# A change to a kernel

A Trainium2 kernel in raw Bass. Each change is traced through the code before it is run; then its result is given, and at the end why.

## The inputs

From the reference program:

~~~python
D_MODEL = 1024
BATCH = 1
SEQ = 256
DEPTH = 2
N_A = DEPTH // 2
N_B = DEPTH - N_A
S5_GROUP = 16
S5_WIDTH = D_MODEL
S5_GROUPS = S5_WIDTH // S5_GROUP
S5_STATE = 64
HEAD_DIM = 64
N_HEADS = D_MODEL // HEAD_DIM
N_KV_HEADS = 4
Q_PER_KV = N_HEADS // N_KV_HEADS
WINDOW = 128
ATTN_BLOCK = 128
ROPE_THETA = 10000.0
PEER_HEADS = 8
PEER_KEY_DIM = 128
PEER_HALF = PEER_KEY_DIM // 2
PEER_N_KEYS = 128
PEER_N_EXPERTS = PEER_N_KEYS * PEER_N_KEYS
PEER_TOPK = 16
PEER_TOKEN_BLOCK = 128
N_COND = 6 * DEPTH + 4
RMS_EPS = 1e-6
NEG_INF = -1e30
kernel_name = "yoco_s5_swa_sink_peer_adaln"
_drawn_inputs = setup_inputs
def setup_inputs(seed: int = 0) -> dict:
    key = jax.random.key(seed)
    ks = jax.random.split(key, 32)
    f32 = jnp.float32
    B, S, D = BATCH, SEQ, D_MODEL
    def nrm(k, shape, s):
        return jax.random.normal(k, shape, f32) * s
    G, P, C = S5_GROUPS, S5_STATE, S5_GROUP
    n = jnp.arange(P, dtype=f32)
    return {
        "x": nrm(ks[0], (B, S, D), 1.0),
        "c": nrm(ks[1], (B, D), 1.0),
        "positions": jnp.broadcast_to(jnp.arange(S, dtype=jnp.int32)[None, :], (B, S)),
        "w_cond": nrm(ks[2], (D, N_COND * D), 0.5 * D ** -0.5),
        "b_cond": nrm(ks[3], (N_COND * D,), 0.02),
        "norm_mix": 1.0 + nrm(ks[4], (DEPTH, D), 0.02),
        "norm_ffn": 1.0 + nrm(ks[5], (DEPTH, D), 0.02),
        "s5_w_in": nrm(ks[6], (N_A, D, S5_WIDTH), D ** -0.5),
        "s5_a_re": -0.5 + nrm(ks[7], (N_A, G, P), 0.01),
        "s5_a_im": math.pi * n + nrm(ks[8], (N_A, G, P), 0.01),
        "s5_log_dt": jax.random.uniform(ks[9], (N_A, G), f32, math.log(1e-3), math.log(1e-1)),
        "s5_b_re": nrm(ks[10], (N_A, G, P, C), (2 * C) ** -0.5),
        "s5_b_im": nrm(ks[11], (N_A, G, P, C), (2 * C) ** -0.5),
        "s5_c_re": nrm(ks[12], (N_A, G, C, P), P ** -0.5),
        "s5_c_im": nrm(ks[13], (N_A, G, C, P), P ** -0.5),
        "s5_d": nrm(ks[14], (N_A, G, C), 1.0),
        "s5_w_glu": nrm(ks[15], (N_A, S5_WIDTH, S5_WIDTH), S5_WIDTH ** -0.5),
        "s5_b_glu": nrm(ks[16], (N_A, S5_WIDTH), 0.02),
        "s5_w_out": nrm(ks[17], (N_A, S5_WIDTH, D), S5_WIDTH ** -0.5),
        "kv_norm": 1.0 + nrm(ks[18], (D,), 0.02),
        "w_kv": nrm(ks[19], (D, 2 * N_KV_HEADS * HEAD_DIM), D ** -0.5),
        "attn_w_q": nrm(ks[20], (N_B, D, N_HEADS * HEAD_DIM), D ** -0.5),
        "attn_sinks": nrm(ks[21], (N_B, N_HEADS), 0.5),
        "attn_w_o": nrm(ks[22], (N_B, N_HEADS * HEAD_DIM, D), (N_HEADS * HEAD_DIM) ** -0.5),
        "peer_w_q": nrm(ks[23], (DEPTH, D, PEER_HEADS * PEER_KEY_DIM), D ** -0.5),
        "peer_sub_keys": nrm(ks[24], (DEPTH, PEER_HEADS, 2, PEER_N_KEYS, PEER_HALF), PEER_HALF ** -0.5),
        "peer_u": nrm(ks[25], (DEPTH, PEER_N_EXPERTS, D), D ** -0.5),
        "peer_v": nrm(ks[26], (DEPTH, PEER_N_EXPERTS, D), 1.0),
        "final_norm": 1.0 + nrm(ks[27], (D,), 0.02),
    }
def setup_inputs(seed=0):
    import zlib
    import numpy as np
    out = dict(_drawn_inputs(seed))
    spreads = {}
    factors = {'norm_mix': 3.529,
     's5_a_re': 22.349,
     's5_b_glu': 5.266,
     'kv_norm': 7.239,
     'attn_sinks': 64.0,
     'final_norm': 9.979}
    for name, (base, spread) in spreads.items():
        noise = np.random.default_rng([zlib.crc32(name.encode()), seed]).standard_normal(out[name].shape)
        drawn = base * np.exp(spread * noise) if base else spread * noise
        out[name] = jnp.asarray(drawn.astype(out[name].dtype))
    for name, factor in factors.items():
        out[name] = (out[name] * factor).astype(out[name].dtype)
    return out
~~~

## The kernel

This version passes the check below. Parts that the changes do not touch are left out, as marked.

~~~python
from contextlib import ExitStack
import concourse.bass as bass
from concourse import mybir
import numpy as np
F32 = mybir.dt.float32
F32R = mybir.dt.float32r
BF16 = mybir.dt.bfloat16
I32 = mybir.dt.int32
U32 = mybir.dt.uint32
ALU = mybir.AluOpType
ACT = mybir.ActivationFunctionType
AX = mybir.AxisListType
P = 128
D = 1024
KC = D // P
T = 256
TB = T // P
EB = 128
HALF = EB // 2
HEADS = 8
TOPK = 16
PAIRS = 32
SLOTS = 4
STRIDE = 8
TWO_PI = 6.283185307179586
MAGIC = 12582912.0
MAGIC15 = 12582912.0 / 32768.0
# ... lines 28 to 41 left out
def positions_in_stream():
    at, n, plain, split = {}, 0, 0, 0
    for name, count, is_split in STREAM:
        at[name] = (n, plain, split)
# ... lines 46 to 49 left out
AT = positions_in_stream()
class Steps:
    def __init__(self, eng, sem):
        self.eng, self.sem, self.n = eng, sem, 0
# ... lines 54 to 56 left out
    def sync(self):
        self.eng.wait_ge(self.sem, self.n)
def rounds(eng, n, body):
    body(0, True, False)
    with eng.Fori(1, n - 1) as r:
        body(r, False, False)
    body(n - 1, False, True)
def build(nc, x_t, c_row_d, b_cond, norms, ident_d, iota_d, time_d, w_cond0, w_cond, w_in, w_glu, w_out,
# ... lines 65 to 67 left out
    with ctx:
        def sb(name, shape, dt=F32, c=ctx):
            return c.enter_context(nc.sbuf_tensor(name, shape, dt))
        def sem(name):
            return ctx.enter_context(nc.semaphore(name))
        xT = sb("xT", [P, KC, T])
        ident = sb("ident", [P, P])
        ones = sb("ones", [P, P])
        zeros = sb("zeros", [P, P])
        iota = sb("iota", [P, P])
        cond = sb("cond", [P, P])
        bcond = sb("bcond", [P, P])
        norm_sb = sb("norm_sb", [P, 6, KC])
        gs = sb("gs", [P, 6, KC])
        c_row = sb("c_row", [P, D])
        cring = sb("cring", [P, 2, D])
        eps_sb = sb("eps_sb", [P, 2])
        big = sb("big", [P, EB * T])
        ring = sb("ring", [P, SLOTS, KC, P])
        HB = big[:, :].rearrange("p (i t) -> p i t", t=T)
        def area(at, *shape, dt=None):
            n = 1
            for s in shape:
                n *= s
            v = big[:, at:at + n]
            if dt is not None:
                v = v.bitcast(dt)
            if len(shape) == 2:
                return v.rearrange("p (a b) -> p a b", a=shape[0])
            if len(shape) == 3:
                return v.rearrange("p (a b c) -> p a b c", a=shape[0], b=shape[1])
            if len(shape) == 4:
                return v.rearrange("p (a b c d) -> p a b c d", a=shape[0], b=shape[1], c=shape[2])
            return v
        sq = area(0, KC, T)
# ... lines 103 to 109 stand in the diff
        bbt = area(20480, KC, 2, P)
        c_re = area(22528, PAIRS, 32)
        c_im = area(23552, PAIRS, 32)
        c_nre = area(24576, PAIRS, 32)
        b_re = area(25600, PAIRS, 32)
        b_im = area(26624, PAIRS, 32)
# ... lines 116 to 122 stand in the diff
        CAND = area(22528, HEADS, TOPK, TOPK)
        EQ = area(24576, HEADS, TOPK, TOPK)
        KEYS = area(26624, HEADS, 2 * P)
# ... lines 126 to 161 left out
        s5_mem = ExitStack()
        lam = sb("lam", [P, 3, PAIRS], c=s5_mem)
        dcol = sb("dcol", [P, KC], c=s5_mem)
        bglu = sb("bglu", [P, KC], c=s5_mem)
        tt = sb("tt", [P, T], c=s5_mem)
        sm = sb("sm", [P, 24, PAIRS], c=s5_mem)
        ang = sb("ang", [P, 4, T], c=s5_mem)
# ... lines 169 to 180 stand in the diff
        w_lo = sb("w_lo", [P, 2, KC, P], F32R)
        a_hi = sb("a_hi", [P, 2, T], F32R)
        a_lo = sb("a_lo", [P, 2, T], F32R)
# ... lines 184 to 186 left out
        i0T = sb("i0T", [P, T])
        i1T = sb("i1T", [P, T])
        g_rest = sb("g_rest", [P, T])
# ... lines 190 to 195 stand in the diff
        s_hi = sem("s_hi")
        s_lo = sem("s_lo")
        s_split = sem("s_split")
        s_evac = sem("s_evac")
        s_dve = sem("s_dve")
# ... lines 201 to 207 stand in the diff
        s_ms = sem("s_ms")
        s_var = sem("s_var")
        s_std = sem("s_std")
# ... lines 211 to 217 stand in the diff
        s_cneg = sem("s_cneg")
        s_bb = sem("s_bb")
        s_bbt = sem("s_bbt")
        s_bbev = sem("s_bbev")
# ... lines 222 to 225 left out
        s_z = sem("s_z")
        s_p1 = sem("s_p1")
        s_p2 = sem("s_p2")
        s_y = sem("s_y")
        s_yev = sem("s_yev")
        s_gl = sem("s_gl")
# ... lines 232 to 265 left out
        SOURCE = {"w_in": w_in, "w_glu": w_glu, "w_out": w_out, "w_kv": w_kv, "attn_q": attn_wq,
# ... lines 267 to 270 left out
        for name, count, _ in STREAM:
# ... lines 272 to 275 left out
        MIX0, FFN0, KVN, MIX1, FFN1, FINAL = range(6)
        SCALE = [1, 4, 13, 7, 10, 15]
        SHIFT = [0, 3, 12, 6, 9, 14]
        def vec(n, ch):
            return cond[:, COND_AT[n] * KC + ch:COND_AT[n] * KC + ch + 1]
# ... lines 281 to 288 stand in the diff
                src = SOURCE[name]
                def load(r, j, freed, by_split):
                    if freed is not None:
                        sp.wait_ge(s_lo if by_split else s_plain, freed)
                    blk = src[r * SLOTS + j] if isinstance(r, int) else \
                        src[bass.ds(r * SLOTS + j, 1)].rearrange("a p n -> p (a n)")
                    sp.dma_start(ring[:, j].rearrange("p a b -> p (a b)"), blk).then_inc(s_slot[j], 16)
# ... lines 296 to 301 left out
                first = split0 if is_split else plain0
# ... lines 303 to 306 left out
                else:
                    for r in range(1, count // SLOTS):
                        for j in range(SLOTS):
                            load(r, j, first + (r - 1) * SLOTS + j + 1, is_split)
                prev = (name, count, is_split)
            sp.wait_ge(s_h, 8 * 6)
            sp.dma_start(out_t, hT).then_inc(s_out, 16)
            sp.wait_ge(s_out, 16)
        @block.gpsimd
        def _(pool):
# ... lines 317 to 328 stand in the diff
            def s5_round(ch, first, last):
                for q in range(4):
                    pr = ch * 4 + q
                    if not (last and q == 3):
                        m2_of(pr + 1, (q + 1) % 2, first and q == 0)
                    pool.wait_ge(s_z, pr + 1)
                    if not (first and q < 2):
                        pool.wait_ge(s_y, pr - 1)
                    nc.gpsimd.tensor_tensor(p2[:, q % 2], zz[:, q % 2], bc(sinT, pr), ALU.mult)\
# ... lines 338 to 340 left out
            for layer in range(2):
                su = AT[f"u{layer}"][2]
                with pool.Fori(0, HALF // SLOTS) as r:
                    for j in range(SLOTS):
                        pool.wait_ge(s_hi, r * SLOTS + (su + j + 1))
                        nc.gpsimd.tensor_tensor(w_lo[:, j % 2], ring[:, j], w_hi[:, j % 2].bitcast(F32),
                                                ALU.subtract).then_inc(s_lo, 1)
# ... lines 348 to 356 left out
                base = 2 * HALF * layer
# ... lines 358 to 362 left out
                def a_low(v, k):
                    pool.wait_ge(s_ahi, EB * layer + v + 1)
                    src = HB[:, v, :] if isinstance(v, int) else HB[:, bass.ds(v, 1), :].rearrange("p a t -> p (a t)")
                    nc.gpsimd.tensor_tensor(a_lo[:, k], src, a_hi[:, k].bitcast(F32), ALU.subtract)\
                        .then_inc(s_alo, 1)
                gates(base + HALF, 0, 0, False)
                def v1(r, first, last):
                    for j in range(SLOTS):
                        g = r * SLOTS + j
                        a_low(g, j % 2)
                        if not (last and j == 3):
                            gates(base + HALF + g + 1, (j + 1) % 2, g + 1, False)
                rounds(pool, HALF // SLOTS, v1)
                with pool.Fori(0, HALF // SLOTS) as r:
                    for j in range(SLOTS):
# ... lines 378 to 391 stand in the diff
                blk = w_cond[i] if isinstance(i, int) else \
                    w_cond[bass.ds(i, 1)].rearrange("a p n -> p (a n)")
# ... lines 394 to 425 stand in the diff
                    nc.scalar.activation(dst[:, ch], dst[:, ch], ACT.Identity, bias=vec(SHIFT[which], ch))\
                        .then_inc(s_h, 1)
# ... lines 428 to 458 stand in the diff
                nc.scalar.activation(sig[:, m], bank[m % 2][:, 0:T], ACT.Sigmoid, bias=bglu[:, m:m + 1])\
                    .then_inc(s_evac, 1)
            def peer(layer):
                act.wait_ge(s_h, 8 * (2 + 3 * layer))
                act.dma_start(KEYS, keys_d[layer]).then_inc(s_keys, 16)
                nc.scalar.copy(h_hi[:], hT).then_inc(s_hhi, 1)
                for m in range(8):
                    evacuate(f"peer_q{layer}", m, qT[:, m])
# ... lines 467 to 471 left out
                n0, _, s0 = AT[f"u{layer}"]
                def hi(r, j, off):
# ... lines 474 to 478 left out
                    nc.scalar.copy(w_hi[:, jj % 2], ring[:, jj]).then_inc(s_hi, 1)
# ... lines 480 to 482 left out
                def exp_gates(tb):
                    act.wait_ge(s_gsub, 2 * layer + tb + 1)
                    dst = route[tb][:, 2]
                    nc.scalar.activation(dst, dst, ACT.Exp).then_inc(s_gexp, 1)
                def gelu(r, j, half):
                    act.wait_ge(s_split, r * 4 + (s0 + half * HALF + j + 1))
                    row = r * 4 + (half * HALF + j)
                    dst = HB[:, row, :] if isinstance(row, int) else \
                        HB[:, bass.ds(row, 1), :].rearrange("p a t -> p (a t)")
                    nc.scalar.activation(dst, bank[j % 2][:, 0:T], ACT.Gelu_apprx_tanh).then_inc(s_evac, 1)
# ... lines 493 to 516 left out
                def a_high(v, k):
                    src = HB[:, v, :] if isinstance(v, int) else HB[:, bass.ds(v, 1), :].rearrange("p a t -> p (a t)")
                    nc.scalar.copy(a_hi[:, k], src).then_inc(s_ahi, 1)
# ... lines 520 to 558 left out
            for dst, src in ((masks, masks_d), (rot, rot_d), (sinks, sinks_d), (freq, freq_d), (pos_i, pos_d)):
                act.dma_start(dst, src).then_inc(s_attin, 16)
# ... lines 561 to 565 left out
            for m in range(2):
                act.wait_ge(s_plain, AT["w_kv"][1] + 2 + m + 1)
                nc.scalar.copy(vN[:, :, m * P:(m + 1) * P],
                               bank[m % 2][:, 0:T].rearrange("p (a b) -> p a b", a=2)).then_inc(s_evac, 1)
# ... lines 570 to 573 left out
            nc.scalar.activation(rcos, rtmp[:, 1], ACT.Sin, scale=-1.0, bias=eps_sb[:, 0:1]).then_inc(s_rtrig, 1)
            for m in range(8):
                evacuate("attn_q", m, qraw[:, m])
                if m == 3:
                    act.wait_ge(s_rope, 2)
                    for src in range(2):
                        for dst in range(2):
                            act.dma_start(kdup[64 * dst:64 * dst + 64, src::2, :],
                                          krot[64 * src:64 * src + 64, :, :]).then_inc(s_kdup, 16)
# ... lines 583 to 615 left out
        def _(dve):
            v = nc.vector
            st = Steps(dve, s_dve)
            def do(ins):
                st.add(ins)
                st.sync()
            def cond_column(col, blk):
                out = cond[:, col:col + 1] if isinstance(col, int) else cond[:, bass.ds(col, 1)]
                v.scalar_tensor_tensor(blk, blk, 1.0, c_row[:], ALU.mult, ALU.mult, accum_out=out)\
                    .then_inc(s_cdone, 1)
            def cond_ring(i, k):
                dve.wait_ge(s_cin[k], i * 8 + (16 - 8 * k))
                cond_column(i + 16, cring[:, k])
            def cond_bias(group):
                dve.wait_ge(s_cdone, COND_FIRST[group + 1])
                cols = slice(COND_FIRST[group], COND_FIRST[group + 1])
                do(v.tensor_tensor(cond[:, cols], cond[:, cols], bcond[:, cols], ALU.add))
            def scales(which):
# ... lines 634 to 652 stand in the diff
            theta, th, tl, acc, n, rl, rh = (sm[:, i] for i in range(7, 14))
            t1, t2 = sm[:, 14], sm[:, 15]
            do(v.tensor_tensor(theta, a_im, sm[:, 0], ALU.mult))
            inv = 1.0 / TWO_PI
            i1 = float(np.float32(np.round(inv * 2.0 ** 14) / 2.0 ** 14))
            i2 = float(np.float32(inv - i1))
            do(v.tensor_scalar(t1, theta, 4097.0, None, ALU.mult))
            do(v.tensor_tensor(t2, t1, theta, ALU.subtract))
            do(v.tensor_tensor(th, t1, t2, ALU.subtract))
            do(v.tensor_tensor(tl, theta, th, ALU.subtract))
            st.add(v.tensor_scalar(th, th, i1, None, ALU.mult))
            st.add(v.tensor_scalar(tl, tl, i1, None, ALU.mult))
            do(v.tensor_scalar(t1, theta, i2, None, ALU.mult))
            do(v.tensor_tensor(tl, tl, t1, ALU.add))
            do(v.tensor_tensor(acc, th, tl, ALU.add))
# ... lines 668 to 677 stand in the diff
            do(v.tensor_tensor(lre, mag, sm[:, 6], ALU.mult))
            st.add(v.tensor_tensor(lim, mag, sm[:, 4], ALU.mult))
            st.add(v.tensor_tensor(den, a_re, a_re, ALU.mult))
# ... lines 681 to 683 left out
            do(v.reciprocal(den, den))
            st.add(v.tensor_tensor(cr, lre, a_re, ALU.mult))
            st.add(v.tensor_tensor(t1, lim, a_im, ALU.mult))
            st.add(v.tensor_tensor(ci, lim, a_re, ALU.mult))
            do(v.tensor_tensor(t2, lre, a_im, ALU.mult))
            st.add(v.tensor_tensor(cr, cr, t1, ALU.add))
# ... lines 690 to 695 stand in the diff
            st.add(v.tensor_tensor(bbtmp[:], b_im, cib, ALU.mult))
            st.add(v.tensor_tensor(bb_im, b_im, crb, ALU.mult))
            st.sync()
            v.tensor_tensor(bb_re, bb_re, bbtmp[:], ALU.subtract).then_inc(s_bb, 1)
# ... lines 700 to 768 stand in the diff
            dve.wait_ge(s_cdone, 24)
            do(v.tensor_tensor(cond[:, 16:24], cond[:, 16:24], bcond[:, 16:24], ALU.add))
            for m in range(8):
# ... lines 772 to 775 left out
            dve.wait_ge(s_cdone, 40)
            do(v.tensor_tensor(cond[:, 24:40], cond[:, 24:40], bcond[:, 24:40], ALU.add))
            scales(FFN0)
# ... lines 779 to 797 left out
            def peer(layer):
                dve.wait_ge(s_hhi, layer + 1)
                v.tensor_tensor(h_lo[:], hT, h_hi[:].bitcast(F32), ALU.subtract).then_inc(s_hlo, 1)
                for tb in range(TB):
# ... lines 802 to 819 left out
                    v.tensor_tensor(route[tb][:, 2], t_top, t_top[:, :, 0:1].broadcast_to([P, HEADS, TOPK]),
                                    ALU.subtract).then_inc(s_gsub, 1)
# ... lines 822 to 830 left out
                for tb in range(TB):
# ... lines 832 to 839 left out
                    v.tensor_tensor(g_part[:, 2, cols], g_rest[:, cols], g_part[:, 1, cols],
                                    ALU.subtract).then_inc(s_rtev, 1)
                dve.wait_ge(s_rtev, 2 * layer + 2)
                st.sync()
                base = 2 * HALF * layer
                su = AT[f"u{layer}"][2]
                def one_hots(group, k, g, half, first2):
# ... lines 847 to 849 left out
                    for idx, out, first_key, width, s in ((i0T, eq_a, half * HALF, HALF, s_eqa),
                                                          (i1T, one_b, 0, P, s_oneb)):
                        tok = idx[:, g * 4:g * 4 + 4] if isinstance(g, int) else idx[:, bass.ds(g * 4, 4)]
                        v.tensor_tensor(out[:, k], tok.unsqueeze(2).broadcast_to([P, 4, width]),
                                        iota[:, first_key:first_key + width].unsqueeze(1)
                                        .broadcast_to([P, 4, width]), ALU.is_equal).then_inc(s, 1)
# ... lines 856 to 859 left out
                def apply_gates(group, k, g, half):
                    if isinstance(g, int) and g == 0:
                        dve.wait_ge(s_evac, e_u + (half + 1) * HALF)
# ... lines 863 to 922 left out
                for ch in range(KC):
                    v.scalar_tensor_tensor(xT[:, ch], bank[2 + ch // 2][:, (ch % 2) * T:(ch % 2) * T + T],
                                           vec(6 * layer + 5, ch), xT[:, ch], ALU.mult, ALU.add).then_inc(s_x, 1)
# ... lines 926 to 944 left out
            for m in range(10):
                src, dst = (kraw[:, m], krot[:, m]) if m < 2 else (qraw[:, m - 2], qrot[:, m - 2])
                dve.wait_ge(s_evac, (PROJ["w_kv"] + m + 1 if m < 2 else PROJ["attn_q"] + m - 1) - 8)
# ... lines 948 to 951 left out
                v.tensor_tensor(dst, ropet[:, 0], ropet[:, 1], ALU.add).then_inc(s_rope, 1)
                dve.wait_ge(s_rope, m + 1)
            for s in range(8):
# ... lines 955 to 966 left out
                flat = own[:, :, :, k0:k0 + nk]
# ... lines 968 to 971 left out
                v.tensor_tensor(esink, sinks[:, kv], rowm, ALU.subtract).then_inc(s_sm, 1)
# ... lines 973 to 975 left out
                v.tensor_tensor(flat, flat, rsum.rearrange("p (a b) -> p a b", a=2).unsqueeze(3)
                                .broadcast_to([P, 2, 2, nk]), ALU.mult).then_inc(s_pn, 1)
# ... lines 978 to 987 left out
        def _(pe):
            mm = nc.tensor.matmul
            def arrived(name, m):
                n = AT[name][0] + m
                pe.wait_ge(s_slot[n % 4], 16 * (n // 4 + 1))
            def project(name, src):
                for m in range(8):
                    arrived(name, m)
                    r = PROJ[name] + m
                    if r >= 2:
                        pe.wait_ge(s_evac, r - 1)
                    for kc in range(KC):
                        last = mm(bank[m % 2][:, 0:T], ring[:, m % 4, kc], src[:, kc], start=kc == 0,
                                  stop=kc == KC - 1)
                    last.then_inc(s_plain, 1)
            def mean_squares(k):
                for half in range(2):
                    pe.wait_ge(s_sq, 2 * k + half + 1)
                    for c in range(4):
# ... lines 1007 to 1013 stand in the diff
                    pe.wait_ge(s_bbev, ch - 1)
                for i, b in enumerate((bb_re, bb_im)):
# ... lines 1016 to 1031 stand in the diff
                for i in range(2):
                    last = mm(bank[2 + q][:, i * T:i * T + T], bbt[rows, ch, i], uT[rows, ch], start=True,
                              stop=True)
                last.then_inc(s_bu, 1)
            for pr in range(4):
                bu_of(pr)
            for ch in range(KC):
                for q in range(4):
# ... lines 1040 to 1045 stand in the diff
                        pe.wait_ge(s_yev, ch)
                    out = bank[7][32 * q:32 * q + 32, 0:T]
                    k = q % 2
                    mm(out, c_re[:, pr], p1[:, k, 0], start=True, stop=False)
# ... lines 1050 to 1056 stand in the diff
                for m in range(8):
                    arrived(name, m)
                    if m >= 2:
                        pe.wait_ge(s_x, x0 + m - 1)
                    for kc in range(KC):
                        last = mm(bank[m % 2][:, 0:T], ring[:, m % 4, kc], src[:, kc], start=kc == 0,
                                  stop=kc == KC - 1)
                    last.then_inc(s_plain, 1)
            project_x("w_out", y2, 0)
            def peer(layer):
                n0, _, s0 = AT[f"u{layer}"]
                name = f"peer_q{layer}"
                pe.wait_ge(s_h, 8 * (2 + 3 * layer))
                for m in range(8):
                    arrived(name, m)
                    if m >= 2:
                        pe.wait_ge(s_evac, PROJ[name] - DONE_BY_X[name] + m - 1)
# ... lines 1074 to 1076 left out
                    last.then_inc(s_plain, 1)
                pe.wait_ge(s_keys, 16 * (layer + 1))
                e0 = PROJ[name] - DONE_BY_X[name] + 8
                pe.wait_ge(s_evac, e0)
# ... lines 1081 to 1089 left out
                def u_block(r, j, half):
                    b = r * STRIDE + (s0 + half * HALF + j)
                    pe.wait_ge(s_hi, b + 1)
                    pe.wait_ge(s_evac, r * STRIDE + (e0 + half * HALF + j - 1))
# ... lines 1094 to 1123 left out
                base = 2 * HALF * layer
# ... lines 1125 to 1163 left out
            for m in range(4):
                arrived("w_kv", m)
                if m >= 2:
                    pe.wait_ge(s_evac, e0 + m - 1)
# ... lines 1168 to 1176 left out
                last.then_inc(s_plain, 1)
            pe.wait_ge(s_attin, 80)
            def rotate(m):
                if m >= 4:
                    pe.wait_ge(s_rope, m - 3)
                src = kraw[:, m] if m < 2 else qraw[:, m - 2]
                mm(bank[2 + m % 4][:, 0:T], rot, src, start=True, stop=True).then_inc(s_rmm, 1)
            pe.wait_ge(s_evac, e0 + 2)
# ... lines 1185 to 1187 left out
            for m in range(8):
                arrived("attn_q", m)
                pe.wait_ge(s_evac, e0 + 4 + m - 1)
# ... lines 1191 to 1193 left out
                last.then_inc(s_plain, 1)
                if m >= 1:
                    pe.wait_ge(s_evac, e0 + 4 + m)
                    rotate(m + 1)
            pe.wait_ge(s_evac, e0 + 12)
# ... lines 1199 to 1247 left out
def lay_out(x, c, positions, w_cond, b_cond, norm_mix, norm_ffn, s5_w_in, s5_a_re, s5_a_im, s5_log_dt,
# ... lines 1249 to 1265 left out
    for half in range(2):
# ... lines 1267 to 1275 left out
    inv_freq = (f(10000.0) ** (-np.arange(0, 64, 2, dtype=f) / f(64))).astype(f)
    order = list(COND_AT)
    cond_rows = w_cond.T.reshape(16, KC, P, D)[order].reshape(P, P, D)
    log_dt = np.broadcast_to(s5_log_dt[0][:, None], (64, 64))
    return {
        "x_t": np.ascontiguousarray(x[0].T.reshape(KC, P, T).transpose(1, 0, 2)),
        "c_row_d": np.ascontiguousarray(np.broadcast_to(c[0], (P, D))),
        "b_cond": np.ascontiguousarray(cols(b_cond).reshape(P, 16, KC)[:, order].reshape(P, P)),
        "norms": np.ascontiguousarray(np.stack([cols(v) for v in (norm_mix[0], norm_ffn[0], kv_norm, norm_mix[1],
                                                                 norm_ffn[1], final_norm)], axis=1)),
# ... lines 1286 to 1292 stand in the diff
        "s5_b": np.ascontiguousarray(np.stack([pad(s5_b_re[0]), pad(s5_b_im[0])], axis=1)),
        "s5_c": np.ascontiguousarray(np.stack([pad(s5_c_re[0].transpose(0, 2, 1)),
                                               pad(s5_c_im[0].transpose(0, 2, 1))], axis=1)),
        "s5_d": cols(s5_d[0].reshape(-1)), "b_glu": cols(s5_b_glu[0]),
        "peer_wq": np.stack([blocks(peer_w_q[i]) for i in range(2)]),
        "keys_d": keys.reshape(2, P, HEADS, 2 * P),
        "u_tab": np.ascontiguousarray(peer_u.reshape(2, EB, P, KC, P).transpose(0, 1, 4, 3, 2)).reshape(2, EB, P, D),
        "v_tab": peer_v.reshape(2, EB, P, D),
# ... lines 1301 to 1305 left out
        "freq_d": np.ascontiguousarray(np.tile(inv_freq, 4)[:, None]),
# ... lines 1307 to 1319 left out
~~~

## The check

Each version is built for the chip and then run in the instruction-level simulator with its race detector on. The run must end, and the outputs must be finite and agree with the reference within bounds. A version can fail by a data race, a semaphore race, a deadlock, NaN or inf, wrong values, a read of memory that it has not written, or a refusal by the build. The simulator fills memory that was never written with NaN and refuses most reads of bytes that still belong to an earlier tile.

## Change 1, to the kernel above

~~~diff
--- before.py
+++ after.py
@@ -103,7 +103,8 @@
         std = area(2048, T)
         rstd = area(2304, T)
         hT = area(16384, KC, T)
-        cond0 = area(2560, 16, D)
+        FIRST_SLOTS = 6
+        cond0 = [area(at, D) for at in (16384, 17408, 18432, 19456, 29696, 30720)]
         cosT = area(0, PAIRS, T)
         sinT = area(8192, PAIRS, T)
         uT = area(18432, KC, T)
@@ -116,7 +117,7 @@
         bb_re = area(27648, PAIRS, 32)
         bb_im = area(28672, PAIRS, 32)
         yT = area(29696, KC, T)
-        gl = area(20480, KC, T)
+        gl = yT
         y2 = area(16384, KC, T)
         sig = area(18432, KC, T)
         SC = [area(18432, HEADS, 2, P), area(20480, HEADS, 2, P)]
@@ -169,12 +170,15 @@
         bu = sb("bu", [P, 2, 2, T], c=s5_mem)
         m1 = sb("m1", [P, 2, 2, T], c=s5_mem)
         m2 = sb("m2", [P, 2, 2, T], c=s5_mem)
-        wz = sb("wz", [P, 2, T], c=s5_mem)
+        wz = sb("wz", [P, 2, 2, T], c=s5_mem)
         zz = sb("zz", [P, 2, 2, T], c=s5_mem)
         p1 = sb("p1", [P, 2, 2, T], c=s5_mem)
         p2 = sb("p2", [P, 2, 2, T], c=s5_mem)
         bbtmp = sb("bbtmp", [P, PAIRS, 32], c=s5_mem)
         s5_mem.close()
+        flat4 = "p a b t -> p (a b) t"
+        NORM_MEM = [([bu[:].rearrange(flat4), m1[:].rearrange(flat4)], zz[:, 0, 0], p1[:, 0, 0])] + \
+            [([sq[:, 0:4], sq[:, 4:8]], std, rstd)] * 4
         h_hi = sb("h_hi", [P, KC, T], F32R)
         h_lo = sb("h_lo", [P, KC, T], F32R)
         w_hi = sb("w_hi", [P, 2, KC, P], F32R)
@@ -190,6 +194,8 @@
         g_part = sb("g_part", [P, 3, T], BF16)
         bank = [ctx.enter_context(nc.psum_tensor(f"bank{i}", [P, 512], F32)) for i in range(8)]
         s_const = sem("s_const")
+        s_crow = sem("s_crow")
+        s_lam = sem("s_lam")
         s_s5in = sem("s_s5in")
         s_slot = [sem(f"s_slot{i}") for i in range(SLOTS)]
         s_plain = sem("s_plain")
@@ -201,7 +207,7 @@
         s_act = sem("s_act")
         s_ones = sem("s_ones")
         s_silu = sem("s_silu")
-        s_c0 = [sem(f"s_c0{i}") for i in range(4)]
+        s_c0 = [sem(f"s_c0{i}") for i in range(FIRST_SLOTS)]
         s_cin = [sem(f"s_cin{i}") for i in range(2)]
         s_cdone = sem("s_cdone")
         s_sq = sem("s_sq")
@@ -211,7 +217,12 @@
         s_hn = sem("s_hn")
         s_h = sem("s_h")
         s_x = sem("s_x")
+        s_turns = sem("s_turns")
+        s_trh = sem("s_trh")
+        s_angc = sem("s_angc")
+        s_angd = sem("s_angd")
         s_ang = sem("s_ang")
+        s_wz = sem("s_wz")
         s_trig = sem("s_trig")
         s_trig0 = sem("s_trig0")
         s_rho = sem("s_rho")
@@ -281,8 +292,14 @@
         block = ctx.enter_context(nc.Block())
         @block.sync
         def _(sp):
-            for i in range(4):
-                sp.dma_start(cond0[:, 4 * i:4 * i + 4], w_cond0[:, 4 * i:4 * i + 4]).then_inc(s_c0[i], 16)
+            sp.dma_start(c_row[:], c_row_d).then_inc(s_crow, 16)
+            for i in range(16):
+                k = i % FIRST_SLOTS
+                if i == 2:
+                    sp.dma_start(xT[:], x_t).then_inc(s_const, 16)
+                if i >= FIRST_SLOTS:
+                    sp.wait_ge(s_cdone, i - FIRST_SLOTS + 1)
+                sp.dma_start(cond0[k], w_cond0[i]).then_inc(s_c0[k], 16)
             prev = None
             for name, count, is_split in STREAM:
                 n0, plain0, split0 = AT[name]
@@ -317,12 +334,18 @@
             nc.gpsimd.memset(ones[:], 1.0).then_inc(s_ones, 1)
             nc.gpsimd.memset(zeros[:], 0.0).then_inc(s_ones, 1)
             nc.gpsimd.memset(eps_sb[:, 0:1], TWO_PI / 4).then_inc(s_ones, 1)
+            nc.gpsimd.memset(eps_sb[:, 1:2], MAGIC).then_inc(s_ones, 1)
+            pool.wait_ge(s_rho, 3)
+            for i in range(0, PAIRS, 4):
+                nc.gpsimd.tensor_tensor(cosT[:, i:i + 4], tt[:].unsqueeze(1).broadcast_to([P, 4, T]),
+                                        sm[:, 13, i:i + 4].unsqueeze(2).broadcast_to([P, 4, T]), ALU.mult)\
+                    .then_inc(s_trh, 1)
             def bc(table, pr):
                 return table[:, pr:pr + 1, :].broadcast_to([P, 2, T])
             def m2_of(pr, k, first2):
                 pool.wait_ge(s_buev, pr + 1)
                 if not first2:
-                    pool.wait_ge(s_z, pr - 1)
+                    pool.wait_ge(s_wz, 2 * (pr - 1))
                 nc.gpsimd.tensor_tensor(m2[:, k], bu[:, k], bc(sinT, pr), ALU.mult).then_inc(s_m2, 1)
             pool.wait_ge(s_trig, 8)
             m2_of(0, 0, True)
@@ -378,14 +401,13 @@
                         a_low(r * SLOTS + (HALF + j), j % 2)
         @block.scalar
         def _(act):
-            for dst, src in ((c_row[:], c_row_d), (xT[:], x_t), (bcond[:], b_cond), (norm_sb[:], norms),
-                             (ident[:], ident_d), (iota[:], iota_d)):
+            for dst, src in ((lam[:], s5_lam), (tt[:], time_d)):
+                act.dma_start(dst, src).then_inc(s_lam, 16)
+            for dst, src in ((bcond[:], b_cond), (norm_sb[:], norms), (ident[:], ident_d), (iota[:], iota_d)):
                 act.dma_start(dst, src).then_inc(s_const, 16)
-            for dst, src in ((lam[:], s5_lam), (tt[:], time_d), (b_re, s5_b[:, 0]), (b_im, s5_b[:, 1]),
-                             (c_re, s5_c[:, 0]), (c_im, s5_c[:, 1]), (dcol[:], s5_d), (bglu[:], b_glu)):
+            for dst, src in ((b_re, s5_b[:, 0]), (b_im, s5_b[:, 1]), (c_re, s5_c[:, 0]), (c_im, s5_c[:, 1]),
+                             (dcol[:], s5_d), (bglu[:], b_glu)):
                 act.dma_start(dst, src).then_inc(s_s5in, 16)
-            act.wait_ge(s_const, 96)
-            nc.scalar.activation(c_row[:], c_row[:], ACT.Silu).then_inc(s_silu, 1)
             def load_cond(i, k):
                 if not (isinstance(i, int) and i < 2):
                     act.wait_ge(s_cdone, i + (16 - 1))
@@ -394,32 +416,29 @@
                 act.dma_start(cring[:, k], blk).then_inc(s_cin[k], 16)
             load_cond(0, 0)
             load_cond(1, 1)
-            act.wait_ge(s_s5in, 128)
+            act.wait_ge(s_lam, 32)
             nc.scalar.activation(sm[:, 0], lam[:, 2], ACT.Exp).then_inc(s_act, 1)
             act.wait_ge(s_rho, 1)
             nc.scalar.activation(sm[:, 2], sm[:, 1], ACT.Exp).then_inc(s_act, 1)
+            act.wait_ge(s_crow, 16)
+            nc.scalar.activation(c_row[:], c_row[:], ACT.Silu).then_inc(s_silu, 1)
+            act.wait_ge(s_ones, 4)
             act.wait_ge(s_rho, 2)
-            act.wait_ge(s_ones, 3)
             nc.scalar.activation(sm[:, 4], sm[:, 3], ACT.Sin, scale=TWO_PI).then_inc(s_trig0, 1)
             nc.scalar.activation(sm[:, 5], sm[:, 3], ACT.Abs).then_inc(s_act, 1)
             act.wait_ge(s_act, 3)
             nc.scalar.activation(sm[:, 6], sm[:, 5], ACT.Sin, scale=-TWO_PI, bias=eps_sb[:, 0:1])\
                 .then_inc(s_trig0, 1)
-            nc.scalar.mul(c_nre, c_re, -1.0).then_inc(s_cneg, 1)
-            nc.scalar.mul(c_im, c_im, -1.0).then_inc(s_cneg, 1)
-            for ch in range(KC):
-                act.wait_ge(s_bbt, ch + 1)
-                nc.scalar.copy(bbt[:, ch].rearrange("p a b -> p (a b)"),
-                               bank[4 + ch % 2][:, 0:256]).then_inc(s_bbev, 1)
             def squares(k, x_count):
                 if x_count:
                     act.wait_ge(s_x, x_count)
                 for half in range(2):
-                    nc.scalar.activation(sq[:, half * 4:half * 4 + 4], xT[:, half * 4:half * 4 + 4],
+                    nc.scalar.activation(NORM_MEM[k][0][half], xT[:, half * 4:half * 4 + 4],
                                          ACT.Square).then_inc(s_sq, 1)
             def root(k):
                 act.wait_ge(s_var, k + 1)
-                nc.scalar.activation(std, rstd, ACT.Sqrt).then_inc(s_std, 1)
+                _, root_k, var_k = NORM_MEM[k]
+                nc.scalar.activation(root_k, var_k, ACT.Sqrt).then_inc(s_std, 1)
             def shifts(which, dst, n):
                 for ch in range(KC):
                     act.wait_ge(s_hn, 8 * n + ch + 1)
@@ -428,31 +447,52 @@
             def evacuate(name, m, dst):
                 act.wait_ge(s_plain, AT[name][1] + m + 1)
                 nc.scalar.copy(dst, bank[m % 2][:, 0:T]).then_inc(s_evac, 1)
-            squares(0, 0)
-            root(0)
-            shifts(MIX0, hT, 0)
-            for g in range(4):
-                act.wait_ge(s_ang, 8 * g + 8)
+            def turns(part):
+                for pr in part:
+                    nc.scalar.activation(sinT[:, pr], tt[:], ACT.Identity, scale=sm[:, 10, pr:pr + 1],
+                                         bias=eps_sb[:, 1:2]).then_inc(s_turns, 1)
+            def trig(g):
+                act.wait_ge(s_ang, 2 * g + 2)
                 part = slice(8 * g, 8 * g + 8)
                 nc.scalar.activation(cosT[:, part], sinT[:, part], ACT.Abs).then_inc(s_act, 1)
                 act.wait_ge(s_act, 4 + g)
                 nc.scalar.activation(cosT[:, part], cosT[:, part], ACT.Sin, scale=-TWO_PI,
                                      bias=eps_sb[:, 0:1]).then_inc(s_trig, 1)
                 nc.scalar.activation(sinT[:, part], sinT[:, part], ACT.Sin, scale=TWO_PI).then_inc(s_trig, 1)
-            for m in range(8):
-                evacuate("w_in", m, uT[:, m])
-            def bu_round(ch, first, last):
+            turns(range(0, 8))
+            act.wait_ge(s_const, 80)
+            squares(0, 0)
+            turns(range(8, PAIRS))
+            root(0)
+            act.wait_ge(s_s5in, 96)
+            nc.scalar.mul(c_nre, c_re, -1.0).then_inc(s_cneg, 1)
+            nc.scalar.mul(c_im, c_im, -1.0).then_inc(s_cneg, 1)
+            trig(0)
+            for ch in range(KC):
+                act.wait_ge(s_bbt, ch + 1)
+                nc.scalar.copy(bbt[:, ch].rearrange("p a b -> p (a b)"),
+                               bank[4 + ch % 2][:, 0:256]).then_inc(s_bbev, 1)
+            trig(1)
+            trig(2)
+            trig(3)
+            shifts(MIX0, hT, 0)
+            evacuate("w_in", 0, uT[:, 0])
+            for ch in range(KC):
                 for q in range(4):
                     pr = ch * 4 + q
                     act.wait_ge(s_bu, pr + 1)
-                    if not (first and q < 2):
+                    if pr >= 2:
                         act.wait_ge(s_m1, pr - 1)
                         act.wait_ge(s_m2, pr - 1)
                     nc.scalar.copy(bu[:, q % 2].rearrange("p a b -> p (a b)"), bank[2 + q][:, :])\
                         .then_inc(s_buev, 1)
-            rounds(act, KC, bu_round)
+                if ch < KC - 1:
+                    evacuate("w_in", ch + 1, uT[:, ch + 1])
+                if ch >= 1:
+                    act.wait_ge(s_yev, ch)
+                    nc.scalar.activation(gl[:, ch - 1], yT[:, ch - 1], ACT.Gelu_apprx_tanh).then_inc(s_gl, 1)
             act.wait_ge(s_yev, 8)
-            nc.scalar.activation(gl, yT, ACT.Gelu_apprx_tanh).then_inc(s_gl, 1)
+            nc.scalar.activation(gl[:, KC - 1], yT[:, KC - 1], ACT.Gelu_apprx_tanh).then_inc(s_gl, 1)
             for m in range(8):
                 load_cond(2 + m, m % 2)
                 act.wait_ge(s_plain, AT["w_glu"][1] + m + 1)
@@ -634,19 +674,21 @@
                 st.add(v.scalar_tensor_tensor(gs[:, which], cond[:, COND_AT[SCALE[which]] * KC:COND_AT[SCALE[which]] * KC + KC], 1.0,
                                               norm_sb[:, which], ALU.add, ALU.mult))
             def stats(k):
+                _, root_k, rstd_k = NORM_MEM[k]
                 dve.wait_ge(s_ms, k + 1)
-                v.tensor_scalar(rstd, bank[0][:, 0:T], 1.0 / D, 1e-6, ALU.mult, ALU.add).then_inc(s_var, 1)
+                v.tensor_scalar(rstd_k, bank[0][:, 0:T], 1.0 / D, 1e-6, ALU.mult, ALU.add).then_inc(s_var, 1)
                 dve.wait_ge(s_std, k + 1)
-                do(v.reciprocal(rstd, std))
+                do(v.reciprocal(rstd_k, root_k))
             def normalise(which, dst):
+                rstd_k = NORM_MEM[0 if which == MIX0 else 1][2]
                 for ch in range(KC):
-                    v.scalar_tensor_tensor(dst[:, ch], xT[:, ch], gs[:, which, ch:ch + 1], rstd,
+                    v.scalar_tensor_tensor(dst[:, ch], xT[:, ch], gs[:, which, ch:ch + 1], rstd_k,
                                            ALU.mult, ALU.mult).then_inc(s_hn, 1)
             def residual(name, gate, m):
                 dve.wait_ge(s_plain, AT[name][1] + m + 1)
                 v.scalar_tensor_tensor(xT[:, m], bank[m % 2][:, 0:T], vec(gate, m), xT[:, m],
                                        ALU.mult, ALU.add).then_inc(s_x, 1)
-            dve.wait_ge(s_s5in, 128)
+            dve.wait_ge(s_lam, 32)
             dve.wait_ge(s_act, 1)
             a_re, a_im = lam[:, 0], lam[:, 1]
             v.tensor_tensor(sm[:, 1], a_re, sm[:, 0], ALU.mult).then_inc(s_rho, 1)
@@ -668,10 +710,11 @@
             do(v.tensor_scalar(n, acc, MAGIC, -MAGIC, ALU.add, ALU.add))
             do(v.tensor_tensor(th, th, n, ALU.subtract))
             do(v.tensor_tensor(acc, th, tl, ALU.add))
-            do(v.tensor_scalar(rh, acc, MAGIC15, -MAGIC15, ALU.add, ALU.add))
+            v.tensor_scalar(sm[:, 3], acc, 0.49999997, -0.49999997, ALU.min, ALU.max).then_inc(s_rho, 1)
+            v.tensor_scalar(rh, acc, MAGIC15, -MAGIC15, ALU.add, ALU.add).then_inc(s_rho, 1)
+            dve.wait_ge(s_rho, 3)
             do(v.tensor_tensor(rl, th, rh, ALU.subtract))
             do(v.tensor_tensor(rl, rl, tl, ALU.add))
-            v.tensor_scalar(sm[:, 3], acc, 0.49999997, -0.49999997, ALU.min, ALU.max).then_inc(s_rho, 1)
             mag, lre, lim, den, cr, ci = (sm[:, i] for i in (2, 16, 17, 18, 19, 20))
             dve.wait_ge(s_trig0, 2)
             dve.wait_ge(s_act, 2)
@@ -690,6 +733,34 @@
             do(v.tensor_tensor(ci, ci, t2, ALU.subtract))
             st.add(v.tensor_tensor(cr, cr, den, ALU.mult))
             do(v.tensor_tensor(ci, ci, den, ALU.mult))
+            for g in range(0, PAIRS, 4):
+                dve.wait_ge(s_turns, g + 4)
+                dve.wait_ge(s_trh, g // 4 + 1)
+                if g:
+                    dve.wait_ge(s_angd, g)
+                for pr in range(g, g + 4):
+                    v.scalar_tensor_tensor(ang[:, pr % 4], sinT[:, pr], -MAGIC, cosT[:, pr], ALU.add,
+                                           ALU.subtract).then_inc(s_angc, 1)
+                for pr in range(g, g + 4):
+                    dve.wait_ge(s_angc, pr + 1)
+                    v.scalar_tensor_tensor(sinT[:, pr], tt[:], rl[:, pr:pr + 1], ang[:, pr % 4], ALU.mult,
+                                           ALU.subtract).then_inc(s_angd, 1)
+                dve.wait_ge(s_angd, g + 4)
+                part = sinT[:, g:g + 4]
+                v.tensor_scalar(part, part, 0.49999997, -0.49999997, ALU.min, ALU.max).then_inc(s_ang, 1)
+                if g == 0:
+                    dve.wait_ge(s_silu, 1)
+                for i in range(g // 2, g // 2 + 2):
+                    dve.wait_ge(s_c0[i % FIRST_SLOTS], 16 * (i // FIRST_SLOTS + 1))
+                    cond_column(i, cond0[i % FIRST_SLOTS])
+                if g == 8:
+                    stats(0)
+            dve.wait_ge(s_const, 80)
+            cond_bias(0)
+            scales(MIX0)
+            st.sync()
+            normalise(MIX0, hT)
+            dve.wait_ge(s_s5in, 96)
             crb = cr.unsqueeze(2).broadcast_to([P, PAIRS, 32])
             cib = ci.unsqueeze(2).broadcast_to([P, PAIRS, 32])
             st.add(v.tensor_tensor(bb_re, b_re, crb, ALU.mult))
@@ -700,69 +771,60 @@
             dve.wait_ge(s_bb, 1)
             do(v.tensor_tensor(bbtmp[:], b_re, cib, ALU.mult))
             v.tensor_tensor(bb_im, bb_im, bbtmp[:], ALU.add).then_inc(s_bb, 1)
-            dve.wait_ge(s_const, 96)
-            dve.wait_ge(s_silu, 1)
-            for i in range(16):
-                if i % 4 == 0:
-                    dve.wait_ge(s_c0[i // 4], 16)
-                cond_column(i, cond0[:, i])
-            cond_bias(0)
-            scales(MIX0)
-            st.sync()
-            stats(0)
-            normalise(MIX0, hT)
-            for pr in range(PAIRS):
-                k, w = ang[:, pr % 2], ang[:, 2 + pr % 2]
-                do(v.tensor_scalar(w, tt[:], acc[:, pr:pr + 1], MAGIC, ALU.mult, ALU.add))
-                do(v.tensor_scalar(k, w, -MAGIC, None, ALU.add))
-                do(v.scalar_tensor_tensor(w, tt[:], rh[:, pr:pr + 1], k, ALU.mult, ALU.subtract))
-                do(v.scalar_tensor_tensor(k, tt[:], rl[:, pr:pr + 1], w, ALU.mult, ALU.add))
-                v.tensor_scalar(sinT[:, pr], k, 0.49999997, -0.49999997, ALU.min, ALU.max).then_inc(s_ang, 1)
             def bc(table, pr):
                 return table[:, bass.ds(pr, 1), :].broadcast_to([P, 2, T]) if not isinstance(pr, int) \
                     else table[:, pr:pr + 1, :].broadcast_to([P, 2, T])
             def m1_of(pr, k):
                 dve.wait_ge(s_buev, pr + 1)
                 v.tensor_tensor(m1[:, k], bu[:, k], bc(cosT, pr), ALU.mult).then_inc(s_m1, 1)
+            def p1_of(pr, k, first2):
+                dve.wait_ge(s_z, pr + 1)
+                if not first2:
+                    dve.wait_ge(s_y, pr - 1)
+                v.tensor_tensor(p1[:, k], zz[:, k], bc(cosT, pr), ALU.mult).then_inc(s_p1, 1)
+            def y_of(ch):
+                dve.wait_ge(s_y, ch * 4 + 4)
+                chs = slice(ch, ch + 1) if isinstance(ch, int) else bass.ds(ch, 1)
+                flat = "p a t -> p (a t)"
+                v.scalar_tensor_tensor(yT[:, chs].rearrange(flat), uT[:, chs].rearrange(flat), dcol[:, chs],
+                                       bank[7][:, 0:T], ALU.mult, ALU.add).then_inc(s_yev, 1)
             dve.wait_ge(s_trig, 8)
             m1_of(0, 0)
-            base = st.n
-            PER = 8
             def s5_round(ch, first, last):
                 for q in range(4):
                     pr = ch * 4 + q
                     k = q % 2
-                    if not (last and q == 3):
-                        m1_of(pr + 1, (q + 1) % 2)
+                    early = first and q < 2
                     dve.wait_ge(s_m1, pr + 1)
                     dve.wait_ge(s_m2, pr + 1)
-                    v.tensor_tensor(wz[:, 0], m1[:, k, 0], m2[:, k, 1], ALU.add).then_inc(s_dve, 1)
-                    v.tensor_tensor(wz[:, 1], m1[:, k, 1], m2[:, k, 0], ALU.subtract).then_inc(s_dve, 1)
-                    dve.wait_ge(s_dve, ch * PER + (base + 2 * q + 2))
-                    if not (first and q < 2):
+                    if not early:
+                        dve.wait_ge(s_z, pr - 1)
+                    v.tensor_tensor(wz[:, k, 0], m1[:, k, 0], m2[:, k, 1], ALU.add).then_inc(s_wz, 1)
+                    v.tensor_tensor(wz[:, k, 1], m1[:, k, 1], m2[:, k, 0], ALU.subtract).then_inc(s_wz, 1)
+                    if not (first and q == 0):
+                        p1_of(pr - 1, (q + 1) % 2, first and q < 3)
+                    if not (last and q == 3):
+                        if not (first and q == 0):
+                            dve.wait_ge(s_wz, 2 * pr)
+                        m1_of(pr + 1, (q + 1) % 2)
+                    dve.wait_ge(s_wz, 2 * pr + 2)
+                    if not early:
+                        dve.wait_ge(s_p1, pr - 1)
                         dve.wait_ge(s_p2, pr - 1)
                     magp = mag[:, bass.ds(pr, 1)] if not isinstance(pr, int) else mag[:, pr:pr + 1]
                     magb = magp.broadcast_to([P, T])
-                    v.tensor_tensor_scan(zz[:, k, 0], magb, wz[:, 0], 0.0, ALU.mult, ALU.add)
-                    v.tensor_tensor_scan(zz[:, k, 1], magb, wz[:, 1], 0.0, ALU.mult, ALU.add).then_inc(s_z, 1)
-                    dve.wait_ge(s_z, pr + 1)
-                    if not (first and q < 2):
-                        dve.wait_ge(s_y, pr - 1)
-                    v.tensor_tensor(p1[:, k], zz[:, k], bc(cosT, pr), ALU.mult).then_inc(s_p1, 1)
-                dve.wait_ge(s_y, ch * 4 + 4)
-                col = (ch % 2) * 256 if isinstance(ch, int) else 0
-                chs = slice(ch, ch + 1) if isinstance(ch, int) else bass.ds(ch, 1)
-                flat = "p a t -> p (a t)"
-                dcol_c = dcol[:, chs]
-                v.scalar_tensor_tensor(yT[:, chs].rearrange(flat), uT[:, chs].rearrange(flat), dcol_c,
-                                       bank[7][:, 0:T], ALU.mult, ALU.add).then_inc(s_yev, 1)
+                    v.tensor_tensor_scan(zz[:, k, 0], magb, wz[:, k, 0], 0.0, ALU.mult, ALU.add)
+                    v.tensor_tensor_scan(zz[:, k, 1], magb, wz[:, k, 1], 0.0, ALU.mult, ALU.add).then_inc(s_z, 1)
+                    if q == 1 and not first:
+                        y_of(ch - 1)
             rounds(dve, KC, s5_round)
-            st.n = base + PER * KC
+            p1_of(PAIRS - 1, 1, False)
+            y_of(KC - 1)
             for m in range(8):
                 cond_ring(m, m % 2)
                 dve.wait_ge(s_evac, PROJ["w_glu"] + m + 1)
                 if m == 0:
-                    dve.wait_ge(s_gl, 1)
+                    dve.wait_ge(s_gl, KC)
                 v.tensor_tensor(y2[:, m], gl[:, m], sig[:, m], ALU.mult).then_inc(s_y2, 1)
             for i in range(8, 12):
                 cond_ring(i, i % 2)
@@ -1007,7 +1069,8 @@
                         kc = half * 4 + c
                         last = mm(bank[0][:, 0:T], ones[:], sq[:, kc], start=kc == 0, stop=kc == KC - 1)
                 last.then_inc(s_ms, 1)
-            pe.wait_ge(s_const, 96)
+            pe.wait_ge(s_ones, 2)
+            mean_squares(0)
             pe.wait_ge(s_bb, 2)
             for ch in range(KC):
                 if ch >= 2:
@@ -1016,16 +1079,26 @@
                     last = nc.tensor.transpose(bank[4 + ch % 2][:, i * P:i * P + P],
                                                b[:, 4 * ch:4 * ch + 4].rearrange("p a b -> p (a b)"), ident[:])
                 last.then_inc(s_bbt, 1)
-            pe.wait_ge(s_ones, 2)
-            mean_squares(0)
+            def w_in_part(m, part):
+                if part == 0:
+                    arrived("w_in", m)
+                    if m >= 2:
+                        pe.wait_ge(s_evac, m - 1)
+                for kc in (2 * part, 2 * part + 1):
+                    last = mm(bank[m % 2][:, 0:T], ring[:, m % 4, kc], hT[:, kc], start=kc == 0,
+                              stop=kc == KC - 1)
+                if part == 3:
+                    last.then_inc(s_plain, 1)
             pe.wait_ge(s_h, 8)
-            project("w_in", hT)
+            for m in range(2):
+                for part in range(4):
+                    w_in_part(m, part)
             pe.wait_ge(s_bbev, 8)
             pe.wait_ge(s_cneg, 2)
-            pe.wait_ge(s_evac, 8)
-            rb = 0
             def bu_of(pr):
                 ch, q = pr // 4, pr % 4
+                if q == 0:
+                    pe.wait_ge(s_evac, ch + 1)
                 if pr >= 4:
                     pe.wait_ge(s_buev, pr - 3)
                 rows = slice(32 * q, 32 * q + 32)
@@ -1040,6 +1113,8 @@
                     pr = 4 * ch + q
                     if pr + 4 < PAIRS:
                         bu_of(pr + 4)
+                    if ch + 2 < KC:
+                        w_in_part(ch + 2, q)
                     pe.wait_ge(s_p1, pr + 1)
                     pe.wait_ge(s_p2, pr + 1)
                     if q == 0 and ch >= 1:
@@ -1050,7 +1125,7 @@
                     mm(out, c_nre[:, pr], p2[:, k, 1], start=False, stop=False)
                     mm(out, c_im[:, pr], p1[:, k, 1], start=False, stop=False)
                     mm(out, c_im[:, pr], p2[:, k, 0], start=False, stop=True).then_inc(s_y, 1)
-            pe.wait_ge(s_gl, 1)
+            pe.wait_ge(s_gl, KC)
             project("w_glu", gl)
             pe.wait_ge(s_y2, 8)
             def project_x(name, src, x0):
@@ -1286,7 +1361,7 @@
         "ident_d": np.eye(P, dtype=f),
         "iota_d": np.ascontiguousarray(np.broadcast_to(np.arange(P, dtype=f), (P, P))),
         "time_d": np.ascontiguousarray(np.broadcast_to(np.arange(T, dtype=f), (P, T))),
-        "w_cond0": np.ascontiguousarray(cond_rows[0:16].transpose(1, 0, 2)),
+        "w_cond0": np.ascontiguousarray(cond_rows[0:16]),
         "w_cond": np.ascontiguousarray(cond_rows[16:]), "w_in": blocks(s5_w_in[0]), "w_glu": blocks(s5_w_glu[0]),
         "w_out": blocks(s5_w_out[0]),
         "s5_lam": np.ascontiguousarray(np.stack([pair(s5_a_re[0]), pair(s5_a_im[0]), pair(log_dt)], axis=1)),
~~~

### Trace

1. The diff, hunk by hunk.
- `cond0` becomes six D-word slots at 16384 to 19456 and at 29696, 30720 of `big`. `gl` becomes `yT`.
- `wz` doubles. `NORM_MEM` puts the first norm's squares in `bu` and `m1`, its root in `zz[:, 0, 0]` and its variance in `p1[:, 0, 0]`. Norms 1 to 4 keep `sq`, `std`, `rstd`.
- New semaphores: `s_crow`, `s_lam`, `s_turns`, `s_trh`, `s_angc`, `s_angd`, `s_wz`. `s_c0` grows to six.
- SP loads `c_row`, `xT` and the 16 cond blocks. Pool writes MAGIC into `eps_sb[:, 1:2]` and tt*rh into `cosT`.
- ACT: new load groups, `turns`, `trig`, per-chunk evacuation and gelu. DVE: angle loop, cond columns, `stats(0)`, pipelined S5 round.
- PE: `mean_squares(0)` moves ahead of the transposes. `w_in` is split into parts. `w_cond0` is no longer transposed on the host.

2. `cond0` ring. Block i uses slot i % 6. SP waits `s_cdone` >= i-5 before reusing a slot; for i=6 that is 1, the completion of column 0. DVE waits `16 * (i // 6 + 1)` on the slot semaphore: i=0 gives 16, i=6 gives 32, i=15 (slot 3, third use) gives 48. A slot's second DMA is issued only after DVE passed its first wait, so two DMAs never share a count. The host shape [16, P, D] fits `w_cond0[i]`. The slots lie on later `hT`, `uT`, `yT`; `cond_bias(0)` waits for `s_cdone` before `normalise` writes `hT`. This closes.

3. Load counts. `s_const` gets `bcond`, `norm_sb`, `ident`, `iota` and `xT`, five times 16 = 80, and both waits ask 80. `s_lam` gets 2 x 16 = 32. `s_s5in` gets six loads = 96. `s_ones` has four memsets, and ACT waits 4 before it uses `eps_sb`.

4. Angles. sm index 10 is `acc`, 12 `rl`, 13 `rh`. `s_rho` reaches 2 with the sm[:, 3] write, after `acc` was synced, and 3 with `rh`. Pool waits 3 and ACT waits 2. `turns` writes tt*acc+MAGIC into `sinT`; DVE forms k - tt*rh in `ang`, then tt*rl minus that, which is the old formula. At g=0 the waits are `s_turns` 4 and `s_trh` 1; at g=28 they are 32 and 8. `ang` slots are reused after `s_angd` >= g. `trig(g)` waits `s_ang` 2g+2, which is 8 at g=3, and eight adds occur. Columns are g//2 and g//2+1, that is 0 to 15. The values close.

5. First norm, writer side. `squares(0, 0)` executes `nc.scalar.activation(NORM_MEM[k][0][half], xT[...], ACT.Square).then_inc(s_sq, 1)` with k=0. Half 0 lands in `bu` and half 1 in `m1`, each 4 x 256 words, so the shapes agree. `root(0)` reads `p1[:, 0, 0]` and writes `zz[:, 0, 0]`; `stats(0)` and `normalise(MIX0)` use the same names.

6. First norm, reader side. Does PE read those bytes? `mean_squares(k)` waits `s_sq` >= 2k+half+1, sets `kc = half * 4 + c` and issues `mm(bank[0][:, 0:T], ones[:], sq[:, kc], ...)`. That line is context in the diff, so it still names `sq` = `area(0, KC, T)`, words 0 to 2047 of `big`. For k=0 nothing writes squares there, and no PE matmul names `bu` or `m1` for the norm.

7. Who does touch words 0 to 2047 then? `cosT = area(0, PAIRS, T)` puts `cosT[:, 0:8]` exactly there. Pool writes `cosT[:, i:i + 4]` after `pool.wait_ge(s_rho, 3)`, at i=0 words 0 to 1023 and at i=4 words 1024 to 2047. Is that ordered against the PE read? PE's waits are `s_ones` 2, raised by Pool memsets ahead of the `cosT` writes, and `s_sq` 1 and 2. ACT, before `s_sq`, has waited on `s_lam`, `s_rho` 1, `s_crow`, `s_ones` 4, `s_rho` 2, its own `s_act` 3 and `s_const` 80. None is `s_trh`, and `s_rho` 2 comes before the count that lets Pool start. In the other direction Pool waits on nothing from PE before these writes. So Pool's write and PE's read of the same bytes have no edge between them.

8. What else would be met there? If Pool were late, PE would read memory never written. On likely timing Pool is early: its first two chunks start at `s_rho` 3, while ACT still does Silu, two Sin, Abs, eight `turns` and waits for the 1 MiB `xT` queued behind three 512 KiB loads. The bytes then hold tt*rh, finite, and the variance would be wrong. The missing order remains on every schedule. ACT's own `trig(0)` write of `cosT` follows `root(0)`, which follows `s_ms`, so that pair is ordered.

9. S5 pipeline. `m2_of(pr)` waits `s_wz` >= 2(pr-1), both `wz` ops of pair pr-2, the last readers of that m2 slot. `wz[:, k]` is rewritten after `s_z` >= pr-1. The scan overwrites `zz[:, k]` after `s_p1` and `s_p2` >= pr-1. At pair 1, `m1_of(2)` waits `s_wz` 2, which covers m1 slot 0. `y_of(ch-1)` at q=1 waits `s_y` 4ch, reachable because `p1_of(4ch-1)` was issued at q=0; PE's `s_yev` wait of ch follows it. The last `p1_of(31, 1)` matches 31 % 2.

10. PE against ACT. At ch=0, q=0, `bu_of(4)` waits `s_evac` 2; ACT reaches `evacuate("w_in", 1)` after copies 0 to 3, whose `s_bu` PE raised before the loop. `w_in_part(2, 0)` then waits `s_evac` 1. At ch=5 the last part is m=7. At ch=6 `bu_of(28)` waits 8, and eight evacuations exist. No cycle. `gl` in place over `yT` takes KC = 8 increments, and both readers wait 8.

11. Space. `wz` adds 2 KiB inside `s5_mem`, whose tensors come to about 40 KiB, while `h_hi`, `h_lo`, `w_hi`, `w_lo` and the rest after `s5_mem.close()` appear to take more in that same region. The growth is small.

12. Ranking. The stale `sq` in `mean_squares` for k=0 is certain. It first shows as an unordered Pool write of `cosT[:, 0:4]` against PE's read of `sq[:, 0:4]`, ahead of any wrong output. An uninitialised read is possible only if Pool lags, and wrong values would be seen only if nothing reported the race. The forecast is a data race.

Verdict before the run: it fails with a data race (chance of passing: 3 in 100).

### Result

The version failed with a data race.

~~~text
RaceCondition: Single-core race (core 0)
READ(big) without proper synchronization with prior op WRITE(big) which is Pool instruction #10, but this READ is only synchronized with Pool instructions through #8.
Prior Instruction I-440 :  PL TensorTensor wait:S[s_rho]>=3 out=[dt.float32@big_set:[[32768, 128], [1, 1024]]] in=[dt.float32@tt_set:[[256, 128], [0, 4], [1, 256]], dt.float32@sm_set+416:[[768, 128], [1, 4], [0, 256]]] op=AluOpType.mult  update:S[s_trh]++1
Current Instruction I-6145 :  PE Matmult wait:S[s_sq]>=1 out=[dt.float32@bank0_set:[[512, 128], [1, 256]]] in=[dt.float32@big_set:[[32768, 128], [1, 256]], dt.float32@ones_set:[[128, 128], [1, 128]]] start_tensor_calc=True stop_tensor_calc=False tile_size=(128, 128) tile_position=(0, 0) 
~~~

## Trying a fix

Step 7 found this fault: Pool instruction #10, `s_rho`>=3, writes words 0 to 1023 of `big` as `cosT`, while the PE matmul under `s_sq`>=1 reads words 0 to 255 as `sq[:, kc]`. The repair must supply the `NORM_MEM[k]` source in `mean_squares`; a wait would leave wrong data.

~~~diff
--- before.py
+++ after.py
@@ -1068,5 +1068,6 @@
                     for c in range(4):
                         kc = half * 4 + c
-                        last = mm(bank[0][:, 0:T], ones[:], sq[:, kc], start=kc == 0, stop=kc == KC - 1)
+                        last = mm(bank[0][:, 0:T], ones[:], NORM_MEM[k][0][half][:, c], start=kc == 0,
+                                  stop=kc == KC - 1)
                 last.then_inc(s_ms, 1)
             pe.wait_ge(s_ones, 2)
~~~

For k=0 PE now reads `bu` and `m1`, whose writers raise `s_sq` 1 and 2, and leaves `cosT` alone. Their later writers follow `stats(0)`, which waits for `s_ms`. For later norms the two halves name the same words of `sq` as before. No count or space changes. The remaining risk is a second fault in the reordered angle or S5 pipeline, where the printed waits appear to close. Chance of passing: 88 in 100.

The patched version passed the check.

The pass confirms that reading `NORM_MEM[k][0][half][:, c]` removes the reported race and that no second fault stood behind it in the simulator; the patched version was not run on a chip. The patch cures the fault: PE sums the squares that `s_sq` guards. It adds no wait and gives up no part of the change. The later calls of `mean_squares` are among the left-out lines, so that their k picks an entry of `NORM_MEM` that names `sq` is supported by the pass and not by printed code.

## Why change 1 failed

The rule that decides the case comes from the message: a read must be synchronised with the earlier write of the same bytes. A wait on an earlier Pool instruction does not cover a later one.

Before the change, the squares were written and read through the same `sq`, ordered by `s_sq`. ACT first wrote `cosT` after `shifts(MIX0, hT, 0)`, so nothing else touched those words while PE read them.

By the code, a chip would be harmed in either order (not run). PE would sum leftover bytes or `tt*rh` instead of squares, giving a wrong variance. The Trainium skill's overview likewise calls unsynchronised access to the same memory a real hazard.

The trace in hindsight. Steps 6 and 7 decided it: the context line that still names `sq`, then the overlap with `cosT[:, 0:8]` and the missing `s_trh` edge. The result shows that Pool's write came first in the simulator, so the unwritten read of step 8 was not met. The wrong variance there remains not run. Step 11 guessed at the space because some allocations are left out, and step 2 relied on `COND_FIRST`, which is not printed. The patched version supports the closings in steps 2 to 5 and 9 to 11, as it changes only the operand of one matmul.

To carry over. When a change moves a buffer through a new table of names, list every reader on every engine, the unchanged context lines included. For each one that keeps the old name, find who now writes those bytes.
